# A change to a kernel

A Trainium2 kernel in Tile for eight cores. Each change is traced through the code before it is run; then its result is given, and at the end why.

## The inputs

From the reference program:

~~~python
D_MODEL = 1024
BATCH = 1
SEQ = 512
DEPTH = 2
N_MIXERS = 2
N_Q_HEADS = 16
N_KV_HEADS = 2
HEAD_DIM = 64
QKV_DIM = (N_Q_HEADS + 2 * N_KV_HEADS) * HEAD_DIM
WINDOW = 128
ATTN_BLOCK = 128
N_REL_BUCKETS = 32
REL_MAX_DISTANCE = 128
CONV_DIM = D_MODEL
CONV_WIDTH = 3
N_GROUPS = 4
EXPERTS_PER_GROUP = 8
N_EXPERTS = N_GROUPS * EXPERTS_PER_GROUP
TOP_K_IN_GROUP = 2
EXPERT_FF = 512
MOE_BLOCK = 128
RMS_EPS = 1e-5
N_ATTN_LAYERS = (DEPTH + 1) // 2
N_CONV_LAYERS = DEPTH // 2
kernel_name = "hybrid_swa_shortconv_hmoe"
_drawn_inputs = setup_float32
def setup_float32(seed: int = 0) -> dict:
    key = jax.random.key(0)
    ks = jax.random.split(key, 24)
    f32 = jnp.float32
    nrm = lambda k, shape, s: (jax.random.normal(k, shape, f32) * s)
    D = D_MODEL
    return {
        "x": nrm(ks[0], (BATCH, SEQ, D), 1.0),
        "norm_mix": 1.0 + nrm(ks[1], (DEPTH, D), 0.02),
        "norm_ffn": 1.0 + nrm(ks[2], (DEPTH, D), 0.02),
        "final_norm": 1.0 + nrm(ks[3], (D,), 0.02),
        "rel_bias": nrm(ks[4], (N_REL_BUCKETS, N_Q_HEADS), 0.5),
        "attn_w_qkv": nrm(ks[5], (N_ATTN_LAYERS, D, QKV_DIM), D ** -0.5),
        "attn_b_qkv": nrm(ks[6], (N_ATTN_LAYERS, QKV_DIM), 0.02),
        "attn_w_o": nrm(ks[7], (N_ATTN_LAYERS, N_Q_HEADS * HEAD_DIM, D), (N_Q_HEADS * HEAD_DIM) ** -0.5),
        "attn_b_o": nrm(ks[8], (N_ATTN_LAYERS, D), 0.02),
        "attn_sinks": nrm(ks[9], (N_ATTN_LAYERS, N_Q_HEADS), 1.0),
        "conv_w_in": nrm(ks[10], (N_CONV_LAYERS, D, 3 * CONV_DIM), D ** -0.5),
        "conv_w": nrm(ks[11], (N_CONV_LAYERS, CONV_WIDTH, CONV_DIM), CONV_WIDTH ** -0.5),
        "conv_w_out": nrm(ks[12], (N_CONV_LAYERS, CONV_DIM, D), CONV_DIM ** -0.5),
        "moe_w_group": nrm(ks[13], (DEPTH, D, N_GROUPS), D ** -0.5),
        "moe_b_group": nrm(ks[14], (DEPTH, N_GROUPS), 0.01),
        "moe_w_expert": nrm(ks[15], (DEPTH, D, N_EXPERTS), D ** -0.5),
        "moe_b_expert": nrm(ks[16], (DEPTH, N_EXPERTS), 0.01),
        "moe_w_gate_up": nrm(ks[17], (DEPTH, N_EXPERTS, D, 2 * EXPERT_FF), D ** -0.5),
        "moe_w_down": nrm(ks[18], (DEPTH, N_EXPERTS, EXPERT_FF, D), EXPERT_FF ** -0.5),
    }
def setup_float32(seed=0):
    import zlib
    import numpy as np
    out = dict(_drawn_inputs(seed))
    spreads = {}
    factors = {}
    for name, (base, spread) in spreads.items():
        noise = np.random.default_rng([zlib.crc32(name.encode()), seed]).standard_normal(out[name].shape)
        drawn = base * np.exp(spread * noise) if base else spread * noise
        out[name] = __import__('jax').numpy.asarray(drawn.astype(out[name].dtype))
    for name, factor in factors.items():
        out[name] = (out[name] * factor).astype(out[name].dtype)
    return out
def setup_inputs():
    return {k: jnp.asarray(v).astype(jnp.bfloat16) for k, v in setup_float32(0).items()}
~~~

## The kernel

This version passes the check below. Parts that the changes do not touch are left out, as marked.

~~~python
import numpy as np
import concourse.bass as bass
from concourse import mybir
from concourse.replica_groups import get_cc_xor_peer_info
BF = mybir.dt.bfloat16
HF = mybir.dt.float16
F32 = mybir.dt.float32
ALU = mybir.AluOpType
ACTF = mybir.ActivationFunctionType
AX = mybir.AxisListType
ALL = [list(range(8))]
CAP = 64
EPS = 1e-5
WARM = {"b": 3, "o": 3, "a": 4, "g0": 12, "g1": 12, "s": 3, "h": 3, "z": 4, "xc": 7, "y": 4}
POINTS = {
    "o0": (2, 1), "o1": (0, 1), "x0": (6, 1), "g0": (0, 1), "c00": (5, 1), "c01": (1, 1),
    "xc": (6, 1), "y0": (13, 1), "y1": (0, 1), "x1": (6, 1), "g1": (0, 1), "c10": (0, 0), "c11": (0, 0),
}
def input_shard_spec():
    r = ("core_a", "core_b", "hbm")
    return {
        "conv_w": (None, None, r),
    }
def _bucket_onehot():
    oh = np.zeros((33, 383), np.float32)
    for j in range(383):
        d = 255 - j
        if 0 <= d < 128:
            if d < 16:
                b = d
            else:
                b = 16 + int(np.float32(np.log(np.float32(d) / np.float32(16))) / np.float32(np.log(128 / 16)) * np.float32(16))
                b = min(b, 31)
            oh[b, j] = 1.0
        else:
            oh[32, j] = 1.0
    return oh
def _consts():
    p = np.arange(128)
    ident = np.eye(128)
    j2 = (p[:, None] % 64 == p[None, :] % 64) * 1.0
    u = (p[:, None] < 64) * (p[:, None] < (p[None, :] % 64)) * 1.0
    ones = np.ones((128, 128))
    iota = np.tile(np.repeat(np.arange(64.0), 4)[None, :], (128, 1))
    return np.concatenate([ident, j2, u, ones, iota], axis=1).astype(np.float16), np.concatenate([ident, ident[::-1]], axis=1)
def kernel(tc, ins, outs):
    import ml_dtypes
    nc = tc.nc
    V, A, P, T, G = nc.vector, nc.scalar, nc.sync, nc.tensor, nc.gpsimd
    out = outs[0][0]
    x_in = ins["x"][0]
    ch, cb = _consts()
    cst_d = nc.inline_tensor(ch, name="cst_d")
# ... lines 54 to 56 left out
    with contextlib.ExitStack() as es:
# ... lines 58 to 63 left out
        dp = es.enter_context(tc.tile_pool(name="dp", bufs=1, space=bass.MemoryType.DRAM))
        half = cp.tile([128, 1], F32, name="half")
        V.memset(half[:], -0.5)
        def order(later_, earlier):
            tc.add_manual_dep(
                later_.ins, earlier.ins.name,
                mybir.DependencyInfo(mybir.DependencyClass.NoSync, mybir.DependencyReason.SCHED_ONLY),
                reason="keep this order on the engine")
            return later_
        def rsqrt(o, i):
            ms = sp.tile([128, 1], F32, name="ms")
            V.tensor_scalar(ms[:], i, EPS, None, ALU.add)
            G.tensor_tensor(o, ms[:], half[:], op=ALU.pow)
        def ps(shape=(128, 512), dt=F32):
            return pp.tile(list(shape), dt, name="ps", tag="ps")
        cst = cp.tile([128, 768], HF, name="cst")
        cstb = cp.tile([128, 256], BF, name="cstb")
        rows = cp.tile([37, 128], BF, name="rows")
        rowm = cp.tile([16, 128], BF, name="rowm")
        oh = cp.tile([33, 384], BF, name="oh", tag="oh")
        rb = cp.tile([33, 16], BF, name="rb")
        V.memset(rb[32:33, :], -1e30)
        A.dma_start(out=cstb[:], in_=cstb_d[:])
        warm = cp.tile([128, 1], F32, name="warm")
        A.activation(warm[:], half[:], ACTF.Exp)
        A.dma_start(out=rowm[:], in_=ins["norm_mix"][:, :].rearrange("l (c p) -> (l c) p", p=128))
        G.dma_start(out=rb[0:32, :], in_=ins["rel_bias"][:, :])
        G.dma_start(out=oh[:, 0:383], in_=oh_d[:])
        def warmup(n, rhs, lhs, behind=None):
            pw = ps()
            w = rhs.free_size()
            for _ in range(n):
                mm = T.matmul(pw[:, 0:w], lhs, rhs, start=True, stop=True)
                if behind is not None:
                    order(mm, behind)
        gpid = G.partition_id()
        x = b8.tile([128, 4, 1024], BF, name="x", tag="b8")
# ... lines 101 to 111 left out
        sink = cp.tile([128, 2], BF, name="sink")
        G.dma_start(out=sink[:], in_=ins["attn_sinks"][:, bass.ds(gpid * 2, 2)].partition_broadcast(128))
        wqkv = ins["attn_w_qkv"][0].rearrange("(c p) n -> p c n", p=128)
        wqkv_t = wm.tile([128, 8, 384], BF, name="wqkv_t", tag="qkv")
# ... lines 116 to 121 left out
        def follow(ins_):
            if tail:
                order(ins_, tail[0])
            tail[:] = [ins_]
        def need(n):
            feed(n - nfed[0])
        def feed(n):
            for _ in range(max(0, min(n, len(stream)))):
                if small:
                    small.pop(0)()
                dst, src = stream.pop(0)
                ins_ = P.dma_start(out=dst(), in_=src)
                nfed[0] += 1
                deps = [prev[-4].ins.name] if len(prev) >= 4 else []
                if gate:
                    deps.append(gate.pop().ins.name)
                for d in deps:
                    tc.add_manual_dep(
                        ins_.ins, d,
                        mybir.DependencyInfo(mybir.DependencyClass.Sync, mybir.DependencyReason.DATA),
                        reason="pace the weight stream")
                follow(ins_)
                prev.append(ins_)
        def point(name, inst):
            n, held = POINTS[name]
            feed(n)
            gate[:] = [inst] if held else []
        def lazy(shape, name, tag, pool):
            box = []
            def get():
                if not box:
                    box.append(pool.tile(shape, BF, name=name, tag=tag))
                return box[0]
            return get
        def queue_wide(get, dram):
            src = dram.rearrange("(c p) n -> p c n", p=128)
            for c in range(8):
                stream.append((lambda c=c: get()[:, c, :], src[:, c, :]))
        wo = sp.tile([128, 1024], BF, name="wo", tag="hT", bufs=1)
        stream.append((lambda: wo[:], ins["attn_w_o"][0, bass.ds(pid * 128, 128), :]))
        def queue_experts(l):
            W = [(lazy([128, 8, 1024], "gu", "gu", wp), lazy([128, 4, 1024], "dn", "dn", wp)) for _ in range(4)]
            def gu(e):
                queue_wide(W[e][0], ins["moe_w_gate_up"][l, bass.ds(pid * 4 + e, 1)].rearrange("o k n -> (o k) n"))
            def dn(e, cs):
                dv = ins["moe_w_down"][l, bass.ds(pid * 4 + e, 1)].rearrange("o k n -> (o k) n").rearrange("(c p) n -> p c n", p=128)
                for c in cs:
                    stream.append((lambda c=c: W[e][1]()[:, c, :], dv[:, c, :]))
            def dnq(e, q):
                dv = ins["moe_w_down"][l, bass.ds(pid * 4 + e, 1)].rearrange("o k n -> (o k) n").rearrange("(c p) (f q n) -> p c f q n", p=128, f=2, q=2)
                for f in range(2):
                    stream.append((lambda f=f: W[e][1]()[:].rearrange("p c (f q n) -> p c f q n", f=2, q=2)[:, :, f, q, :], dv[:, :, f, q, :]))
# ... lines 174 to 184 left out
        bv = cp.tile([128, 64], BF, name="bv")
        xo = cp.tile([128, 512], BF, name="xo", tag="scr")
        bo = cp.tile([33, 1024], BF, name="bo")
        wr8 = cp.tile([128, 2, 36], BF, name="wr8")
        bes = []
        def later(o, i):
            small.append(lambda: follow(P.dma_start(out=o, in_=i)))
        ident = cst[:, 0:128]
# ... lines 193 to 196 left out
        identf = cp.tile([128, 128], F32, name="identf")
        jf = cp.tile([128, 128], F32, name="jf")
        ends = {}
        def seq(e, inst):
            if e in ends:
                order(inst, ends[e])
            ends[e] = inst
            return inst
        ssa = cp.tile([128, 4], F32, name="ssa")
        ssb = cp.tile([128, 4], F32, name="ssb")
        rs = cp.tile([128, 4], F32, name="rs")
        junk = cp.tile([128, 512], BF, name="junk")
        junk2 = cp.tile([128, 512], HF, name="junk2")
        wz = cp.tile([128, 512], HF, name="wz", tag="scr2")
# ... lines 211 to 213 left out
        rsb = cp.tile([16, 384], BF, name="rsb")
        G.memset(rsb[:], 0.0)
        ones16 = cp.tile([128, 128], HF, name="ones16", tag="oA")
        G.memset(ones16[:], 1.0)
        gmix = cp.tile([128, 16], F32, name="gmix")
        xnT = b8.tile([128, 8, 512], HF, name="xnT", tag="b8")
        pg_, pr = ps((128, 16), BF), ps()
        for t in range(4):
# ... lines 222 to 225 left out
            for c in range(8):
                mm = seq("T", T.transpose(pts[c // 2][:, c % 2, t * 128:(t + 1) * 128], x[:, t, c * 128:(c + 1) * 128], identb))
            seq("A", A.activation(junk[:, 0:512], x[:, t, 0:512], ACTF.Square, scale=1.0 / 32, accum_out=ssa[:, t:t + 1]))
            seq("V", V.scalar_tensor_tensor(junk2[:], x[:, t, 512:1024], 1.0 / 1024, x[:, t, 512:1024], ALU.mult, ALU.mult, accum_out=ssb[:, t:t + 1]))
            if t == 2:
                seq("V", V.tensor_copy(gmix[:], pg_[:]))
        pq, pk, pv = ps(), ps(), ps((128, 4, 128))
        def evac(c):
            pt = pts[c // 2][:, c % 2, :]
            if c not in (2, 3, 6):
                seq("V", V.tensor_scalar(xnT[:, c, :], pt, gmix[:, c:c + 1], None, ALU.mult))
            else:
                seq("A", A.activation(xnT[:, c, :], pt, ACTF.Copy, scale=gmix[:, c:c + 1]))
        for c in (0, 2, 1, 3):
            evac(c)
        seq("V", V.scalar_tensor_tensor(ssa[:], ssa[:], EPS, ssb[:], ALU.add, ALU.add))
        G.tensor_tensor(rs[:], ssa[:], half[:].to_broadcast([128, 4]), op=ALU.pow)
        seq("V", V.tensor_copy(rsb[:, 0:383], pr[0:16, 0:383]))
        for c in (4, 6, 5, 7):
            evac(c)
        warmup(WARM["b"], wz[:], wz[:, 0:128], behind=mm)
        rd = dp.tile([16, 384], BF, name="rd")
        follow(P.dma_start(out=cst[:, 0:256], in_=cst_d[:, 0:256]))
        feed(3)
        follow(P.dma_start(out=rd[:], in_=rsb[:]))
        feed(3)
        bias = cp.tile([128, 2, 256], BF, name="bias", tag="bias")
        for h in range(2):
            row = rd[bass.ds(pid * 2 + h, 1), :]
            src = bass.AP(tensor=row.tensor, offset=row.offset, ap=[[1, 128], [1, 256]])
            follow(P.dma_start(out=bias[:, h, :], in_=src))
        later(bv[:], bq[:, bass.ds(kvo + 1152, 64)].partition_broadcast(128))
        later(cst[:, 256:768], cst_d[:, 256:768])
        for l in range(2):
            later(wr8[:, l, 0:4], ins["moe_w_group"][l, bass.ds(pid * 128, 128), :])
            later(wr8[:, l, 4:36], ins["moe_w_expert"][l, bass.ds(pid * 128, 128), :])
        for f in range(2):
            fs = slice(f * 64, f * 64 + 64)
            later(xo[fs, :], x_in[bass.ds(pid * 64, 64), f * 512:(f + 1) * 512])
        later(bo[0:1, :], ins["attn_b_o"][:, :])
        later(bo[32:33, :], ins["final_norm"].rearrange("(o n) -> o n", o=1))
        for l in range(2):
            be = cp.tile([128, 36], BF, name=f"be{l}")
            later(be[:, 0:4], ins["moe_b_group"][l:l + 1, :].partition_broadcast(128))
            later(be[:, 4:36], ins["moe_b_expert"][l:l + 1, :].partition_broadcast(128))
            bes.append(be)
        feed(9)
        for i, c in enumerate((0, 2, 1, 3, 4, 6, 5, 7)):
            seq("T", T.matmul(pq[:], wq[:, c, :], xnT[:, c, :], start=(i == 0), stop=(i == 7)))
        dg = cp.tile([128, 4, 128], HF, name="dg", tag="h_b")
        for t in range(4):
            seq("V", V.tensor_scalar(dg[:, t, :], ident, rs[:, t:t + 1], None, ALU.mult))
        pR = ps()
        seq("T", T.matmul(pR[:], ones16[:], dg[:].rearrange("p t n -> p (t n)"), start=True, stop=True))
        rall = cp.tile([128, 512], F32, name="rall", tag="h_a")
        seq("A", A.activation(rall[:], pR[:], ACTF.Copy))
        pt = ps((128, 512), BF)
        seq("T", T.transpose(pt[:, 0:37], rows[:], identb[0:37, 0:37]))
        gcols = cp.tile([128, 38], F32, name="gcols")
        seq("V", V.tensor_copy(gcols[:, 16:37], pt[:, 16:37]))
        seq("V", V.tensor_scalar(gcols[:, 37:38], gcols[:, 35:36], 0.125, None, ALU.mult))
        G.tensor_copy(identf[:], ident)
        G.tensor_copy(jf[:], cst[:, 128:256])
        for c in range(8):
            for d in range(2):
# ... lines 291 to 294 left out
        qT = cp.tile([128, 512], HF, name="qT", tag="qT")
        kT = cp.tile([128, 514], HF, name="kT", tag="kT")
        qs = sp.tile([128, 512], F32, name="qs", tag="y")
        ks_ = sp.tile([128, 512], F32, name="ks", tag="y")
        nsink = cp.tile([128, 2, 2], F32, name="nsink")
        for i in range(2):
            cs = slice(i * 256, i * 256 + 256)
            seq("V", V.scalar_tensor_tensor(qs[:, cs], pq[:, cs], 0.125, rall[:, cs], ALU.mult, ALU.mult))
            seq("A", A.activation(qT[:, cs], qs[:, cs], ACTF.Identity, bias=gcols[:, 37:38]))
        vs = sp.tile([128, 4, 64], F32, name="vs", tag="th")
        for t in range(4):
            seq("A", A.activation(vs[:, t, :], pv[:, t, 0:64], ACTF.Copy, scale=rs[:, t:t + 1]))
        v = cp.tile([128, 4, 65], HF, name="v")
        V.memset(v[:, :, 64:65], 1.0)
# ... lines 309 to 311 left out
            seq("V", V.tensor_tensor(ks_[:, cs], pk[:, cs], rall[:, cs], op=ALU.mult))
            seq("V", V.tensor_scalar(kT[:, cs], ks_[:, cs], gcols[:, 36:37], None, ALU.add))
        seq("V", V.tensor_scalar(nsink[:], sink[:].unsqueeze(2).to_broadcast([128, 2, 2]), -1.0, None, ALU.mult))
# ... lines 315 to 327 left out
        oT = cp.tile([128, 512], HF, name="oT", tag="oT")
        es_ = cp.tile([128, 2, 2, 2], F32, name="es_")
        den = cp.tile([128, 2, 2, 2], F32, name="den")
        pos = [ps((128, 2, 2, 65)) for _ in range(2)]
        pbs = {}
        for pr_ in range(2):
            for h in range(2):
                s = sc[h, pr_]
                nm = sp.tile([128, 2], F32, name="nm", bufs=4)
                if pr_ == 0:
                    seq("V", V.tensor_reduce(nm[:, 0:1], s[:, 0, 128:256], axis=AX.X, op=ALU.max, negate=True))
                    seq("V", V.tensor_reduce(nm[:, 1:2], s[:, 1, :], axis=AX.X, op=ALU.max, negate=True))
                else:
                    seq("V", V.tensor_reduce(nm[:], s[:], axis=AX.X, op=ALU.max, negate=True))
                seq("V", V.tensor_tensor(nm[:], nm[:], nsink[:, h, :], op=ALU.min))
                G.tensor_tensor(es_[:, pr_, h, :], nm[:], nsink[:, h, :], op=ALU.subtract)
                pb = sp.tile([128, 2, 256], HF, name="pb", bufs=4)
# ... lines 345 to 350 left out
        def pv_of(pr_, h, eng):
# ... lines 352 to 354 left out
            pT = sp.tile([128, 4, 128], HF, name="pT", bufs=3)
# ... lines 356 to 361 left out
                seq("V", V.tensor_copy(pT[:, f0:, :], pt[:, f0:, :]))
            pts[h, pr_] = pT
        def pos_of(pr_, h):
            pT = pts[h, pr_]
            for bb in range(2):
                blk = pr_ * 2 + bb
                kbs = [1] if blk == 0 else [0, 1]
                for kb in kbs:
                    seq("T", T.matmul(pos[pr_][:, bb, h, :], pT[:, bb * 2 + kb, :], v[:, blk - 1 + kb, :], start=(kb == kbs[0]), stop=(kb == 1)))
        def norm_of(pr_):
            seq("V", V.tensor_tensor(den[:, pr_], pos[pr_][:, :, :, 64].rearrange("p b h -> p h b"), es_[:, pr_], op=ALU.add))
            seq("V", V.reciprocal(den[:, pr_], den[:, pr_]))
            on = sp.tile([128, 2, 2, 64], HF, name="on")
            seq("V", V.tensor_tensor(on[:], pos[pr_][:, :, :, 0:64], den[:, pr_].rearrange("p h b -> p b h").unsqueeze(3).to_broadcast([128, 2, 2, 64]), op=ALU.mult))
            return on
        def oT_of(pr_, on):
            pt = ps((128, 2, 128), HF)
            for bb in range(2):
                seq("T", T.transpose(pt[:, bb, :], on[:, bb].rearrange("p h d -> p (h d)"), ident))
            seq("A", A.activation(oT[:, pr_ * 256:(pr_ + 1) * 256], pt[:].rearrange("p b q -> p (b q)"), ACTF.Copy))
        pv_of(0, 0, "V")
        pv_of(0, 1, "V")
# ... lines 384 to 390 left out
        oT_of(0, on0)
        warmup(WARM["a"], wz[:, 0:256], wz[:, 0:128], behind=ends["T"])
        on1 = norm_of(1)
        oT_of(1, on1)
        nex = [0]
        def exchange(dst, src, behind=None, **kw):
            nex[0] += 1
            with tc.collective(replica_groups=ALL, shared_outs=[dst], sems=1, stream=f"x{nex[0]}") as cc:
                (recv,) = cc.sems
                if behind is not None:
                    go = sp.tile([128, 1], F32, name="go")
                    tc.add_manual_dep(
                        G.memset(go[:], 0.0).ins, behind.ins.name,
                        mybir.DependencyInfo(mybir.DependencyClass.Sync, mybir.DependencyReason.DATA),
                        reason="send behind the weights")
                inc = cc.remote_dma_broadcast_einops(dst, src, remote_sem=recv, **kw)
                cc.wait_inc(recv, inc, acquire=[dst])
        wra = cp.tile([128, 8, 72], BF, name="wra")
        exchange(wra[:], wr8[:].rearrange("p l n -> p (l n)"), repeat="R p f -> S p R f")
        wrf = []
        for l in range(2):
            w = cp.tile([128, 8, 36], F32, name=f"wrf{l}")
            G.tensor_tensor(w[:], wra[:, :, l * 36:(l + 1) * 36], gcols[:, 16 + 8 * l:24 + 8 * l].unsqueeze(2).to_broadcast([128, 8, 36]), op=ALU.mult)
            wrf.append(w)
        need(1)
        def project(name, lhs, w):
            part = b8.tile([128, 2, 8, 256], HF, name="part", tag="b8")
            rcv = b8.tile([128, 2, 8, 256], HF, name="rcv", tag="b8")
            wv_ = w[:].rearrange("p (f q n) -> p f q n", f=2, q=2)
            for k in range(2):
                for i in range(4):
                    pc = ps((128, 2, 256))
                    for r in range(2):
                        for f in range(2):
                            mm = T.matmul(pc[f * 64:f * 64 + 64, r, :], lhs[:, (2 * i + r) * 64:(2 * i + r) * 64 + 64], wv_[:, f, k, :], start=True, stop=True)
                    if i % 2 == 0:
                        A.activation(part[:, k, 2 * i:2 * i + 2, :], pc[:], ACTF.Copy)
                    else:
                        last = V.tensor_copy(part[:, k, 2 * i:2 * i + 2, :], pc[:])
                exchange(rcv[:, k], part[:, k], rearrange="R p S f -> S p R f")
                point(f"{name}{k}", last)
            return rcv, mm
        orcv, last_mm = project("o", oT, wo)
        warmup(WARM["o"], oT[:], ident, behind=last_mm)
        diag = cp.tile([128, 3, 128], HF, name="diag", tag="oh")
        for j in range(3):
            G.tensor_scalar(diag[:, j, :], ident, gcols[:, 32 + j:33 + j], None, ALU.mult)
        def add_square(o, s1, psum, res, keep=None):
            cut = 256 if isinstance(psum, list) else 320
            for k in range(2):
                ks = slice(0, cut) if k == 0 else slice(cut, 512)
                pk_ = psum[k][:, 0:256] if isinstance(psum, list) else psum[:, ks]
                if keep is None:
                    V.tensor_tensor(o[:, ks], pk_, res[:, ks], op=ALU.add)
                else:
                    V.scalar_tensor_tensor(o[:, ks], pk_, keep[:], res[:, ks], ALU.mult, ALU.add)
                if k == 0:
                    A.activation(junk[:, ks], o[:, ks], ACTF.Square, scale=1.0 / 32, accum_out=s1[:, k:k + 1])
                else:
                    V.scalar_tensor_tensor(junk2[:, 0:512 - cut], o[:, ks], 1.0 / 1024, o[:, ks], ALU.mult, ALU.mult, accum_out=s1[:, k:k + 1])
        def rstd_of(s1):
            pj = ps()
            for k in range(2):
                T.matmul(pj[:, 0:1], jf[:], s1[:, k:k + 1], start=(k == 0), stop=(k == 1))
            r1 = sp.tile([128, 1], F32, name="r1")
            rsqrt(r1[:], pj[:, 0:1])
            return r1
        h = cp.tile([128, 512], F32, name="h", tag="h_a")
        s1 = sp.tile([128, 2], F32, name="s1")
        phh = [ps(), ps()]
        for k in range(2):
            for f in range(2):
                T.matmul(phh[k][f * 64:f * 64 + 64, 0:256], ones[0:1, 0:64], bo[0:1, f * 512 + k * 256:f * 512 + k * 256 + 256], start=True, stop=False)
        for k in range(2):
            for R in range(8):
                mm = T.matmul(phh[k][:, 0:256], ident, orcv[:, k, R, :], start=False, stop=(R == 7))
        add_square(h, s1, phh, xo)
        def dense(l, h, xn2, gt):
            xT = sp.tile([128, 4, 2, 64], HF, name="xT", tag="xgT", bufs=1)
            pt = ps((128, 4, 128), HF)
            for j in range(4):
                T.transpose(pt[:, j, :], xn2[:, j * 128:(j + 1) * 128], ident)
            V.tensor_tensor(xT[:], pt[:].rearrange("p j (f t) -> p j f t", f=2),
                            gcols[:, 16 + 8 * l:24 + 8 * l].rearrange("p (f j) -> p j f", f=2).unsqueeze(3).to_broadcast([128, 4, 2, 64]), op=ALU.mult)
            gh = sp.tile([128, 32], F32, name="sel")
            V.tensor_scalar(gh[:], gt[:], 0.5, None, ALU.mult)
            with tc.For_i(0, 32, 1) as e:
                guv = ins["moe_w_gate_up"][l, bass.ds(e, 1)].rearrange("o (c p) n -> p (o c) n", p=128)
                dnv = ins["moe_w_down"][l, bass.ds(e, 1)].rearrange("o (c p) n -> p (o c) n", p=128)
                pe = ps((128, 8, CAP))
                for c2 in range(4):
                    wb = sp.tile([128, 2, 1024], BF, name="wb", tag=("S", "Sg")[c2 % 2], bufs=1)
                    P.dma_start(out=wb[:], in_=guv[:, 2 * c2:2 * c2 + 2, :])
                    for i in range(2):
                        c = 2 * c2 + i
                        for f in range(8):
                            T.matmul(pe[:, f, :], wb[:, i, f * 128:(f + 1) * 128], xT[:, c % 4, c // 4, :], start=(c == 0 and f == 0), stop=(c == 7 and f == 7))
                th = sp.tile([128, 4, CAP], F32, name="th")
                A.activation(th[:], pe[:, 0:4, :], ACTF.Tanh, scale=0.5)
                gg = sp.tile([128, 4, CAP], F32, name="gg")
                V.scalar_tensor_tensor(gg[:], th[:], 1.0, pe[:, 0:4, :], ALU.add, ALU.mult)
                a = sp.tile([128, 4, CAP], HF, name="a", bufs=4)
                V.tensor_tensor(a[:], gg[:], pe[:, 4:8, :], op=ALU.mult)
                py = ps()
                for c2 in range(2):
                    wb = sp.tile([128, 2, 1024], BF, name="wb", tag=("S", "Sg")[c2 % 2], bufs=1)
                    P.dma_start(out=wb[:], in_=dnv[:, 2 * c2:2 * c2 + 2, :])
                    for i in range(2):
                        k = 2 * c2 + i
                        for f in range(2):
                            T.matmul(py[f * 64:f * 64 + 64, :], a[:, k, :], wb[:, i, f * 512:(f + 1) * 512], start=(k == 0), stop=(k == 3))
                V.scalar_tensor_tensor(h[:], py[:], gh[:, bass.ds(e, 1)], h[:], ALU.mult, ALU.add)
        def moe(l, h, s1, W):
            hT = sp.tile([128, 4, 128], F32, name="hT", bufs=1)
            for j in range(0, 4, 2):
                pt = ps((128, 2, 128))
                for i in range(2):
                    T.transpose(pt[:, i, :], h[:, (j + i) * 128:(j + i + 1) * 128], identf[:])
                A.activation(hT[:, j:j + 2], pt[:], ACTF.Copy)
            r1 = rstd_of(s1)
            xn2 = sp.tile([128, 512], HF, name="xn2", tag="xn2", bufs=1)
            xa = b8.tile([128, 2, 8, 256], HF, name="xa", tag="b8")
            pl = ps()
            for i, c in enumerate((0, 4, 1, 5, 2, 6, 3, 7)):
                for d in range(2):
                    router_mm = T.matmul(pl[d * 64:d * 64 + 64, 0:36], hT[:, c % 4, (c // 4) * 64:(c // 4) * 64 + 64], wrf[l][:, c, :], start=(i == 0), stop=(i == 7))
            lg = sp.tile([128, 36], F32, name="lg")
            first = A.activation(xn2[:, 0:256], h[:, 0:256], ACTF.Copy, scale=r1[:])
            exchange(xa[:, 0], xn2[:, 0:256], repeat="R p f -> S p R f")
            point(f"x{l}", first)
            V.scalar_tensor_tensor(lg[:], pl[:, 0:36], r1[:], bes[l][:], ALU.mult, ALU.add)
            ngm = sp.tile([128, 1], F32, name="ngm")
            V.tensor_reduce(ngm[:], lg[:, 0:4], axis=AX.X, op=ALU.max, negate=True)
            ge = sp.tile([128, 4], F32, name="ge")
            gs = sp.tile([128, 1], F32, name="gs")
            A.activation(ge[:], lg[:, 0:4], ACTF.Exp, bias=ngm[:], accum_out=gs[:])
            V.reciprocal(gs[:], gs[:])
            gmask = sp.tile([128, 4], F32, name="gmask")
            V.tensor_scalar(gmask[:], lg[:, 0:4], ngm[:], 0.0, ALU.add, ALU.is_lt)
            em = sp.tile([128, 4, 8], F32, name="em")
            V.scalar_tensor_tensor(em[:], gmask[:].unsqueeze(2).to_broadcast([128, 4, 8]), -1e30, lg[:, 4:36].rearrange("p (g e) -> p g e", g=4), ALU.mult, ALU.add)
            emf = em[:].rearrange("p g e -> p (g e)")
            t8 = sp.tile([128, 8], F32, name="t8")
            V.max(t8[:], emf)
            mk = sp.tile([128, 32], HF, name="mk")
            V.tensor_scalar(mk[:], emf, t8[:, 1:2], None, ALU.is_ge)
            msk = sp.tile([128, 8, 4], HF, name="msk")
            exchange(msk[:], mk[:], rearrange="R p (S e) -> S p R e")
            nm1 = sp.tile([128, 1], F32, name="nm1")
            nm_i = V.tensor_scalar(nm1[:], t8[:, 0:1], -1.0, None, ALU.mult)
            second = V.tensor_scalar(xn2[:, 256:512], h[:, 256:512], r1[:], None, ALU.mult)
            order(second, nm_i)
            exchange(xa[:, 1], xn2[:, 256:512], repeat="R p f -> S p R f")
            ex = sp.tile([128, 32], F32, name="ex")
            A.activation(ex[:], emf, ACTF.Exp, bias=nm1[:])
            sel = sp.tile([128, 32], F32, name="sel")
            den2 = sp.tile([128, 1], F32, name="den2")
            V.scalar_tensor_tensor(sel[:], emf, t8[:, 1:2], ex[:], ALU.is_ge, ALU.mult, accum_out=den2[:])
            gt = sp.tile([128, 32], F32, name="gt")
            V.reciprocal(den2[:], den2[:])
            last = V.tensor_scalar(gt[:], sel[:], den2[:], gs[:], ALU.mult, ALU.mult)
            g4 = sp.tile([128, 8, 4], F32, name="g4")
            exchange(g4[:], gt[:], rearrange="R p (S e) -> S p R e")
            point(f"g{l}", last)
            warmup(WARM[f"g{l}"], cst[:, 0:512], ident, behind=router_mm)
            pp_ = ps((128, 8, 4))
            T.matmul(pp_[:], umat, msk[:], start=True, stop=False)
            for R in range(7):
                n = 7 - R
                mm = T.matmul(pp_[:, R + 1:, :], ones[0:64, :], msk[0:64, R:R + 1, :].to_broadcast([64, n, 4]), start=False, stop=(R == 6))
            pc_ = ps()
            for R in range(8):
                mm = T.matmul(pc_[:, 0:4], ones[0:64, :], msk[0:64, R, :], start=(R == 0), stop=(R == 7))
            warmup(WARM["s"], cst[:, 0:512], ident, behind=mm)
            t1 = sp.tile([128, 8, 4], F32, name="t1")
            V.scalar_tensor_tensor(t1[:], pp_[:], 1.0, msk[:], ALU.add, ALU.mult)
            posm = sp.tile([128, 8, 4], HF, name="posm")
            V.tensor_scalar(posm[:], t1[:], -1.0, None, ALU.add)
            S = sp.tile([128, 8, CAP, 4], HF, name="S", tag="S", bufs=1)
# ... lines 570 to 572 left out
            Sg = sp.tile([64, 8, 4, CAP], HF, name="Sg", tag="Sg", bufs=1)
            g4h = sp.tile([128, 8, 4], HF, name="g4h")
# ... lines 575 to 578 left out
            xgT = sp.tile([128, 8, 4, CAP], HF, name="xgT", tag="xgT", bufs=1)
            for j in range(4):
                pg = [ps(), ps()]
                for R in range(8):
                    for f in range(2):
                        hs = slice(f * 64, f * 64 + 64)
                        T.matmul(pg[f][:, 0:256], xa[hs, j // 2, R, (j % 2) * 128:(j % 2) * 128 + 128], S[hs, R].rearrange("p s e -> p (s e)"), start=(R == 0), stop=(R == 7))
                gc = 16 + 8 * l + j
                A.activation(xgT[:, j], pg[0][:, 0:256].rearrange("p (s e) -> p e s", e=4), ACTF.Copy, scale=gcols[:, gc:gc + 1])
                V.tensor_scalar(xgT[:, 4 + j], pg[1][:, 0:256].rearrange("p (s e) -> p e s", e=4), gcols[:, gc + 4:gc + 5], None, ALU.mult)
            cnt = sp.tile([128, 1], F32, name="cnt")
            V.tensor_reduce(cnt[:], pc_[:, 0:4], axis=AX.X, op=ALU.max)
            cnts = sp.tile([128, 8, 1], F32, name="cnts")
            exchange(cnts[:], cnt[:], repeat="R p f -> S p R f")
            cmx = sp.tile([128, 1], F32, name="cmx")
            V.tensor_reduce(cmx[:], cnts[:].rearrange("p r o -> p (r o)"), axis=AX.X, op=ALU.max)
            keep = sp.tile([128, 1], F32, name="keep")
            V.tensor_scalar(keep[:], cmx[:], CAP + 0.5, None, ALU.is_lt)
            over = sp.tile([128, 1], mybir.dt.int32, name="over")
            sgT, ys, acts = [], [], {}
            def up(e):
                gu = W[e][0]()
                a = sp.tile([128, 4, CAP], HF, name="a", bufs=4)
                for s_ in range(2):
                    pe = ps((128, 4, CAP))
                    for i, f in enumerate((2 * s_, 2 * s_ + 1, 4 + 2 * s_, 5 + 2 * s_)):
                        for n, c in enumerate((0, 4, 1, 5, 2, 6, 3, 7)):
                            T.matmul(pe[:, i, :], gu[:, c, f * 128:(f + 1) * 128], xgT[:, c, e, :], start=(n == 0), stop=(n == 7))
                    th = sp.tile([128, 2, CAP], F32, name="th")
                    A.activation(th[:], pe[:, 0:2, :], ACTF.Tanh, scale=0.5)
                    gg = sp.tile([128, 2, CAP], F32, name="gg")
                    V.scalar_tensor_tensor(gg[:], th[:], 1.0, pe[:, 0:2, :], ALU.add, ALU.mult)
                    V.tensor_tensor(a[:, 2 * s_:2 * s_ + 2, :], gg[:], pe[:, 2:4, :], op=ALU.mult)
                acts[e] = a
            def sel_t(pair):
                pt = ps((128, 8, 64), HF)
                for R in range(8):
                    T.transpose(pt[:, R, :], Sg[:, R, 2 * pair:2 * pair + 2, :].rearrange("p e s -> p (e s)"), ident[0:64, 0:64])
                sg = sp.tile([128, 8, 64], HF, name="sgT")
                V.tensor_copy(sg[:], pt[:])
                sgT.append(sg)
            yt = [sp.tile([128, 2, 2, 256], HF, name="y") for _ in range(2)]
            def down(pair, q, behind=None):
                py = ps((128, 2, 256))
                for k in range(4):
                    for i in range(2):
                        wd = W[2 * pair + i][1]()[:, k, :].rearrange("p (f q n) -> p f q n", f=2, q=2)
                        mm = T.matmul(py[i * 64:i * 64 + 64], acts[2 * pair + i][:, k, :], wd[:, :, q, :], start=(k == 0), stop=(k == 3))
                        if behind is not None:
                            order(mm, behind)
                if q == 0 or pair == 1:
                    A.activation(yt[pair][:, q], py[:], ACTF.Copy)
                else:
                    V.tensor_copy(yt[pair][:, q], py[:])
                return mm
            h2 = cp.tile([128, 512], F32, name=f"h2_{l}", tag="h_b")
            s2 = sp.tile([128, 2], F32, name="s1")
            rcvs = []
            mm_of = []
            def new_exchange(rcv=None):
                part = b8.tile([128, 2, 8, 256], HF, name="part", tag="b8")
                if rcv is None:
                    rcv = b8.tile([128, 2, 8, 256], HF, name="rcv", tag="b8")[:]
                rcvs.append((part, rcv))
            def combine(k):
                part = rcvs[-1][0]
                pcs = [ps((128, 2, 256)) for _ in range(4)]
                for p_ in range(2):
                    for i in range(4):
                        for r in range(2):
                            for f in range(2):
                                mm = T.matmul(pcs[i][f * 64:f * 64 + 64, r, :], sgT[p_][:, 2 * i + r, :], yt[p_][:, k, f, :], start=(p_ == 0 and r == 0), stop=(p_ == 1 and r == 1))
                                if p_ == 0 and mm_of:
                                    order(mm, mm_of[0])
                mm_of[:] = [mm]
                for i in range(4):
                    if i % 2 == 0:
                        A.activation(part[:, k, 2 * i:2 * i + 2, :], pcs[i][:], ACTF.Copy)
                    else:
                        last = V.tensor_copy(part[:, k, 2 * i:2 * i + 2, :], pcs[i][:])
                return last
            def send(k, last):
                part, rcv = rcvs[-1]
                exchange(rcv[:, k], part[:, k], rearrange="R p S f -> S p R f")
                point(f"c{l}{k}", last)
            def total(n, k):
                for R in range(8):
                    mm = T.matmul(pr2[k][:, 0:256], ident, rcvs[n][1][:, k, R, :],
                             start=(n == 0 and R == 0), stop=(n == len(rcvs) - 1 and R == 7))
                return mm
            base = 1 if l == 0 else 56
            need(base + 8)
            up(0)
# ... lines 672 to 675 left out
            if l == 1:
                last_ = wm.tile([128, 2, 2, 8, 256], BF, name="last", tag="wo")
                order(G.memset(last_[:, 0], 0.0), last_sg)
                fa.extend([last_[:, 0, k] for k in range(2)])
            need(base + 24)
            down(0, 0)
            down(0, 1)
            need(base + 32)
            up(2)
            need(base + 40)
            up(3)
            need(base + 48)
            new_exchange(last_[:, 1].bitcast(HF) if l == 1 else None)
            for k in range(2):
                mm_of[:] = [down(1, k, mm_of[0] if mm_of else None)]
                last = combine(k)
                send(k, last)
            if l == 1:
                warmup(7, cst[:, 0:512], ident, behind=mm_of[0])
            order(V.tensor_scalar(over[:], cmx[:], CAP + 0.5, None, ALU.is_gt), last)
            flag = nc.values_load(over[0:1, 0:1], min_val=0, max_val=1)
            with tc.If(flag > 0, preferred_fallthrough_block=False):
                dense(l, h, xn2, gt)
            pr2 = [ps(), ps()]
            for n in range(len(rcvs)):
                for k in range(2):
                    mm = total(n, k)
            if l == 0:
                warmup(WARM["h"], cst[:, 0:512], ident, behind=mm)
            add_square(h2, s2, pr2, h, keep)
            return h2, s2, r1
        cin_get = lazy([128, 8, 3, 128], "cin", "qkv", wm)
        wout = wm.tile([128, 1024], BF, name="wout", tag="wo")
        wci = ins["conv_w_in"][0].rearrange("(c p) n -> p c n", p=128)
        for k in range(3):
            for c in range(2):
                cs = slice(c * 4, c * 4 + 4)
                stream.append((lambda k=k, cs=cs: cin_get()[:, cs, k, :], wci[:, cs, bass.ds(pid * 128 + k * 1024, 128)]))
        stream.append((lambda: wout[:], ins["conv_w_out"][0, bass.ds(pid * 128, 128), :]))
        W1 = queue_experts(1)
        fa = []
        h2, s1, r0 = moe(0, h, s1, W0)
        fg = cp.tile([128, 512], BF, name="fg", tag="bias")
        pfg = ps()
        for f in range(2):
            T.matmul(pfg[f * 64:f * 64 + 64, :], ones[32:33, 0:64], bo[32:33, f * 512:(f + 1) * 512], start=True, stop=True)
        A.activation(fg[:], pfg[:], ACTF.Copy)
        xc = sp.tile([128, 512], HF, name="xn2", tag="xn2", bufs=1)
        ir0 = sp.tile([128, 1], F32, name="ir0")
        V.reciprocal(ir0[:], r0[:])
        xca = b8.tile([128, 2, 8, 256], HF, name="xca", tag="b8")
        pts = [ps((128, 2, 2, 64), HF) for _ in range(2)]
        for k in range(2):
            ks = slice(k * 256, k * 256 + 256)
            V.tensor_scalar(xc[:, ks], h2[:, ks], r0[:], None, ALU.mult)
            for j in range(2):
                xc_mm = T.transpose(pts[k][:, j].rearrange("p f t -> p (f t)"), xc[:, (2 * k + j) * 128:(2 * k + j + 1) * 128], ident)
        xcT = [cp.tile([128, 2, 2, 64], HF, name=f"xcT{k}", tag="oT") if k == 0 else sp.tile([128, 2, 2, 64], HF, name="xcT", tag="fo0", bufs=1) for k in range(2)]
        for k in range(2):
            last = V.tensor_tensor(xcT[k][:], pts[k][:], gmix[:, 8:16].rearrange("p (f j) -> p j f", f=2)[:, 2 * k:2 * k + 2, :].unsqueeze(3).to_broadcast([128, 2, 2, 64]), op=ALU.mult)
            exchange(xca[:, k], xcT[k][:].rearrange("p j f t -> p (j f t)"), repeat="R p f -> S p R f")
        point("xc", last)
        r1 = rstd_of(s1)
        ratio = sp.tile([128, 1], F32, name="ratio")
        V.tensor_tensor(ratio[:], r1[:], ir0[:], op=ALU.mult)
        ratios = sp.tile([128, 8, 1], F32, name="ratios")
        exchange(ratios[:], ratio[:], repeat="R p f -> S p R f")
        warmup(WARM["xc"], cst[:, 0:512], ident, behind=xc_mm)
        need(56)
        cin = cin_get()
        gates = [ps((128, 8, 64)) for _ in range(3)]
        for half_ in range(2):
            for k in (1, 2, 0):
                if half_ == 1 and k == 2:
                    dr = sp.tile([64, 8, 64], HF, name="dr", tag="sgT")
# ... lines 751 to 761 left out
        ra2 = sp.tile([128, 512], F32, name="ra2", tag="y")
        A.activation(ra2[:], pR[:], ACTF.Square)
        ra = sp.tile([128, 512], F32, name="ra", tag="y")
        A.activation(ra[:], pR[:], ACTF.Copy)
        cgs = cp.tile([128, 512], F32, name="cgs", tag="scr2")
        V.tensor_tensor(cgs[:], cg, ra2[:], op=ALU.mult)
        z = cp.tile([128, 514], HF, name="z", tag="kT")
# ... lines 769 to 773 left out
        bgs = cp.tile([128, 512], F32, name="bgs", tag="h_a")
        V.tensor_tensor(bgs[:], bg, ra[:], op=ALU.mult)
        yc = cp.tile([128, 512], HF, name="yc", tag="qT")
        last = V.tensor_tensor(yc[:], pcv[:], bgs[:], op=ALU.mult)
# ... lines 778 to 783 left out
        h3 = cp.tile([128, 512], F32, name="h3", tag="h_a")
        s1 = sp.tile([128, 2], F32, name="s1")
        add_square(h3, s1, pho, h2)
        h4, s1, _ = moe(1, h3, s1, W1)
        hg = sp.tile([128, 512], F32, name="hg", tag="y")
# ... lines 789 to 793 left out
        for k in range(2):
            fo.append(sp.tile([128, 256], BF, name=f"fo{k}", bufs=1))
# ... lines 796 to 816 left out
~~~

## The check

Each version is built for the chip and then run in the instruction-level simulator with its race detector on. The run must end, and the outputs must be finite and agree with the reference within bounds. A version can fail by a data race, a semaphore race, a deadlock, NaN or inf, wrong values, a read of memory that it has not written, or a refusal by the build. The simulator fills memory that was never written with NaN and refuses most reads of bytes that still belong to an earlier tile. Tile gives a tile its slot at its first write; tiles of one tag take their slots in the order in which the code first writes them, while other ready work may be reordered; a deadlock over slots is found when the kernel is built.

## Change 1, to the kernel above

~~~diff
--- before.py
+++ after.py
@@ -11,7 +11,7 @@
 ALL = [list(range(8))]
 CAP = 64
 EPS = 1e-5
-WARM = {"b": 3, "o": 3, "a": 4, "g0": 12, "g1": 12, "s": 3, "h": 3, "z": 4, "xc": 7, "y": 4}
+WARM = {"b": 3, "o": 3, "a": 4, "g0": 9, "g1": 9, "s": 3, "h": 3, "z": 4, "xc": 7, "y": 4}
 POINTS = {
     "o0": (2, 1), "o1": (0, 1), "x0": (6, 1), "g0": (0, 1), "c00": (5, 1), "c01": (1, 1),
     "xc": (6, 1), "y0": (13, 1), "y1": (0, 1), "x1": (6, 1), "g1": (0, 1), "c10": (0, 0), "c11": (0, 0),
@@ -263,12 +263,12 @@
             fs = slice(f * 64, f * 64 + 64)
             later(xo[fs, :], x_in[bass.ds(pid * 64, 64), f * 512:(f + 1) * 512])
         later(bo[0:1, :], ins["attn_b_o"][:, :])
-        later(bo[32:33, :], ins["final_norm"].rearrange("(o n) -> o n", o=1))
         for l in range(2):
             be = cp.tile([128, 36], BF, name=f"be{l}")
             later(be[:, 0:4], ins["moe_b_group"][l:l + 1, :].partition_broadcast(128))
             later(be[:, 4:36], ins["moe_b_expert"][l:l + 1, :].partition_broadcast(128))
             bes.append(be)
+        later(bo[32:33, :], ins["final_norm"].rearrange("(o n) -> o n", o=1))
         feed(9)
         for i, c in enumerate((0, 2, 1, 3, 4, 6, 5, 7)):
             seq("T", T.matmul(pq[:], wq[:, c, :], xnT[:, c, :], start=(i == 0), stop=(i == 7)))
@@ -413,6 +413,13 @@
             G.tensor_tensor(w[:], wra[:, :, l * 36:(l + 1) * 36], gcols[:, 16 + 8 * l:24 + 8 * l].unsqueeze(2).to_broadcast([128, 8, 36]), op=ALU.mult)
             wrf.append(w)
         need(1)
+        def evac2(part, k, i, pc):
+            if i % 2 == 0:
+                return A.activation(part[:, k, 2 * i:2 * i + 2, :], pc[:], ACTF.Copy)
+            if i == 1:
+                return V.tensor_copy(part[:, k, 2:4, :], pc[:])
+            V.tensor_copy(part[:, k, 6, :], pc[:, 0, :])
+            return A.activation(part[:, k, 7, :], pc[:, 1, :], ACTF.Copy)
         def project(name, lhs, w):
             part = b8.tile([128, 2, 8, 256], HF, name="part", tag="b8")
             rcv = b8.tile([128, 2, 8, 256], HF, name="rcv", tag="b8")
@@ -423,10 +430,7 @@
                     for r in range(2):
                         for f in range(2):
                             mm = T.matmul(pc[f * 64:f * 64 + 64, r, :], lhs[:, (2 * i + r) * 64:(2 * i + r) * 64 + 64], wv_[:, f, k, :], start=True, stop=True)
-                    if i % 2 == 0:
-                        A.activation(part[:, k, 2 * i:2 * i + 2, :], pc[:], ACTF.Copy)
-                    else:
-                        last = V.tensor_copy(part[:, k, 2 * i:2 * i + 2, :], pc[:])
+                    last = evac2(part, k, i, pc)
                 exchange(rcv[:, k], part[:, k], rearrange="R p S f -> S p R f")
                 point(f"{name}{k}", last)
             return rcv, mm
@@ -516,8 +520,6 @@
                     router_mm = T.matmul(pl[d * 64:d * 64 + 64, 0:36], hT[:, c % 4, (c // 4) * 64:(c // 4) * 64 + 64], wrf[l][:, c, :], start=(i == 0), stop=(i == 7))
             lg = sp.tile([128, 36], F32, name="lg")
             first = A.activation(xn2[:, 0:256], h[:, 0:256], ACTF.Copy, scale=r1[:])
-            exchange(xa[:, 0], xn2[:, 0:256], repeat="R p f -> S p R f")
-            point(f"x{l}", first)
             V.scalar_tensor_tensor(lg[:], pl[:, 0:36], r1[:], bes[l][:], ALU.mult, ALU.add)
             ngm = sp.tile([128, 1], F32, name="ngm")
             V.tensor_reduce(ngm[:], lg[:, 0:4], axis=AX.X, op=ALU.max, negate=True)
@@ -533,9 +535,11 @@
             t8 = sp.tile([128, 8], F32, name="t8")
             V.max(t8[:], emf)
             mk = sp.tile([128, 32], HF, name="mk")
-            V.tensor_scalar(mk[:], emf, t8[:, 1:2], None, ALU.is_ge)
+            mk_i = V.tensor_scalar(mk[:], emf, t8[:, 1:2], None, ALU.is_ge)
             msk = sp.tile([128, 8, 4], HF, name="msk")
             exchange(msk[:], mk[:], rearrange="R p (S e) -> S p R e")
+            exchange(xa[:, 0], xn2[:, 0:256], repeat="R p f -> S p R f")
+            point(f"x{l}", mk_i)
             nm1 = sp.tile([128, 1], F32, name="nm1")
             nm_i = V.tensor_scalar(nm1[:], t8[:, 0:1], -1.0, None, ALU.mult)
             second = V.tensor_scalar(xn2[:, 256:512], h[:, 256:512], r1[:], None, ALU.mult)
@@ -595,7 +599,7 @@
             keep = sp.tile([128, 1], F32, name="keep")
             V.tensor_scalar(keep[:], cmx[:], CAP + 0.5, None, ALU.is_lt)
             over = sp.tile([128, 1], mybir.dt.int32, name="over")
-            sgT, ys, acts = [], [], {}
+            sgT, acts, up_mm = [], {}, []
             def up(e):
                 gu = W[e][0]()
                 a = sp.tile([128, 4, CAP], HF, name="a", bufs=4)
@@ -603,7 +607,7 @@
                     pe = ps((128, 4, CAP))
                     for i, f in enumerate((2 * s_, 2 * s_ + 1, 4 + 2 * s_, 5 + 2 * s_)):
                         for n, c in enumerate((0, 4, 1, 5, 2, 6, 3, 7)):
-                            T.matmul(pe[:, i, :], gu[:, c, f * 128:(f + 1) * 128], xgT[:, c, e, :], start=(n == 0), stop=(n == 7))
+                            up_mm[:] = [T.matmul(pe[:, i, :], gu[:, c, f * 128:(f + 1) * 128], xgT[:, c, e, :], start=(n == 0), stop=(n == 7))]
                     th = sp.tile([128, 2, CAP], F32, name="th")
                     A.activation(th[:], pe[:, 0:2, :], ACTF.Tanh, scale=0.5)
                     gg = sp.tile([128, 2, CAP], F32, name="gg")
@@ -640,22 +644,25 @@
                 if rcv is None:
                     rcv = b8.tile([128, 2, 8, 256], HF, name="rcv", tag="b8")[:]
                 rcvs.append((part, rcv))
+            def combine_of(pcs, k, p_, blocks):
+                for i in blocks:
+                    for r in range(2):
+                        for f in range(2):
+                            mm = T.matmul(pcs[i][f * 64:f * 64 + 64, r, :], sgT[p_][:, 2 * i + r, :], yt[p_][:, k, f, :], start=(p_ == 0 and r == 0), stop=(p_ == 1 and r == 1))
+                            if mm_of:
+                                order(mm, mm_of[0])
+                mm_of[:] = [mm]
             def combine(k):
                 part = rcvs[-1][0]
                 pcs = [ps((128, 2, 256)) for _ in range(4)]
-                for p_ in range(2):
-                    for i in range(4):
-                        for r in range(2):
-                            for f in range(2):
-                                mm = T.matmul(pcs[i][f * 64:f * 64 + 64, r, :], sgT[p_][:, 2 * i + r, :], yt[p_][:, k, f, :], start=(p_ == 0 and r == 0), stop=(p_ == 1 and r == 1))
-                                if p_ == 0 and mm_of:
-                                    order(mm, mm_of[0])
-                mm_of[:] = [mm]
+                if k == 0:
+                    mm_of[:] = [up_mm[0]]
+                    combine_of(pcs, k, 0, (0, 1))
+                mm_of[:] = [down(1, k, mm_of[0])]
+                combine_of(pcs, k, 0, (2, 3) if k == 0 else range(4))
+                combine_of(pcs, k, 1, range(4))
                 for i in range(4):
-                    if i % 2 == 0:
-                        A.activation(part[:, k, 2 * i:2 * i + 2, :], pcs[i][:], ACTF.Copy)
-                    else:
-                        last = V.tensor_copy(part[:, k, 2 * i:2 * i + 2, :], pcs[i][:])
+                    last = evac2(part, k, i, pcs[i])
                 return last
             def send(k, last):
                 part, rcv = rcvs[-1]
@@ -687,19 +694,18 @@
             need(base + 48)
             new_exchange(last_[:, 1].bitcast(HF) if l == 1 else None)
             for k in range(2):
-                mm_of[:] = [down(1, k, mm_of[0] if mm_of else None)]
                 last = combine(k)
                 send(k, last)
+            pr2 = [ps(), ps()]
             if l == 1:
-                warmup(7, cst[:, 0:512], ident, behind=mm_of[0])
+                mm = total(0, 0)
+                warmup(4, cst[:, 0:512], ident, behind=mm)
             order(V.tensor_scalar(over[:], cmx[:], CAP + 0.5, None, ALU.is_gt), last)
             flag = nc.values_load(over[0:1, 0:1], min_val=0, max_val=1)
             with tc.If(flag > 0, preferred_fallthrough_block=False):
                 dense(l, h, xn2, gt)
-            pr2 = [ps(), ps()]
-            for n in range(len(rcvs)):
-                for k in range(2):
-                    mm = total(n, k)
+            for k in range(l, 2):
+                mm = total(0, k)
             if l == 0:
                 warmup(WARM["h"], cst[:, 0:512], ident, behind=mm)
             add_square(h2, s2, pr2, h, keep)
~~~

### Trace

1. The hunks in order.
 - `WARM` g0 and g1 drop from 12 to 9, so fewer matmuls go into a scratch `ps` bank.
 - The `final_norm` load into `bo[32:33]` moves behind the four `be` loads in `small`.
 - `evac2` is new. Block 3 is split: V copies `pc[:, 0, :]` and A copies `pc[:, 1, :]`. It returns the A instruction. `project` uses it.
 - In `moe`, the `xa[:, 0]` exchange and `point(f"x{l}", ...)` move behind the `msk` exchange, with gate `mk_i`.
 - `ys` goes and `up_mm` comes.
 - `combine` takes in `down(1, k)` and splits its matmuls through `combine_of`.
 - `pr2` moves before the `If`. For l = 1, `total(0, 0)` runs before it. The warmup drops from 7 to 4. The remaining totals are `range(l, 2)`.

2. Warmup counts. `warmup` writes `pw`, each matmul with `start=True, stop=True`, and nothing reads `pw`. A smaller positive count still writes the tile, so no value changes.

3. The moved `point` raises a question: are `bes[0]` bytes written before `lg` reads them? `feed` pops one `small` entry per streamed weight. The printed entries are bv, cst, wr8 four times, xo twice, and bo row 0, which make nine. Then come be0 group, be0 expert, be1 group, be1 expert and final_norm, fourteen in all.
 - `feed(9)` pops the first nine, up to bo row 0. The two `feed(3)` calls come before the first printed `later`, so they take none of these.
 - `need(1)` asks for a non-positive count. `point("o0")` has count 2, so entries 10 and 11 pop. In the new order these are exactly both halves of be0. In the old order entry 10 was final_norm and only half of be0 would have been loaded, so the two moves belong together.
 - `point("o1")` feeds 0. `lg` then reads `bes[0][:]`, and both DMAs precede it in code, so Tile draws the dependence. Columns 0:4 and 4:36 cover all 36.
 - `point("x0")` then feeds 6: be1 group, be1 expert and final_norm leave, and `small` is empty. `bes[1]` is read in the second `moe`, and `bo[32:33]` at `pfg` after the first one. Both are written earlier.
 - The stream is long enough: `need(base + 48)` with base 1 implies 49 entries, and 6 + 9 + 2 + 6 = 23 of those are used by x0.

 The margin at be0 is zero entries, but it holds. Part of `queue_experts` and the definition of `small` are left out; the printed counts settle this.

4. Does the later x point create a cycle through `gate`? `point` feeds first and then sets the gate, so `mk_i` gates the next feed only. `point("g0")` feeds 0 and overwrites the gate with its own `last`. The `mk_i` gate is never consumed there. The six x0 DMAs take the gate of o1, an A evacuation in `project`, which depends on nothing later on P. `lg` waits for be0, fed at o0 under pacing from earlier DMAs only. No loop.

5. Does swapping the exchanges upset semaphores or b8 slots? Each exchange has its own `stream=f"x{nex[0]}"` and one `recv`. The swap is in code common to all eight cores, so every core numbers msk first and xa second. `xa` is first written by its exchange; between the old and the new place no other b8 tile is first written, so slot order in that tag stays part, rcv, xa. `xn2[:, 0:256]` is written by `first` before it is sent. The two xa halves write disjoint parts of `xa` and are both read only at `pg`. `first` is now an unused name only.

6. `evac2` shapes: `part[:, k, 6, :]` is [128, 256] and `pc[:, 0, :]` is [128, 256] of fp32. Block 1 writes 2:4, blocks 0 and 2 write 0:2 and 4:6, and block 3 writes 6 and 7. All eight are covered. The suspicion is a PSUM collision: V and A read one bank, and the Trainium skill, PSUM page, says even two reads of different engines in the same bank and quadrant collide. Both reads are of one tile, and Tile serializes two engines' accesses to one bank within a tensor. The semaphore for the send covers both writers of `part`, since `exchange` reads the whole `part[:, k]`. Reads are fp32 from PSUM and writes go to SBUF, so the operands are legal.

7. `last` is now an A instruction. As a gate it carries a Sync dependence to a P DMA, which may cross engines. In `order(V.tensor_scalar(over...), last)` it becomes a NoSync SCHED_ONLY edge from A to V, where formerly both were V. Does correctness rest on that edge? `over` reads `cmx`, whose data dependence is separate, and `flag` reads `over`. The edge only shapes the schedule and runs from earlier code to later. Nothing printed forbids it, though the builder's treatment of a cross-engine NoSync edge is not visible; it is a residual doubt.

8. `combine` by hand, k = 0. `up_mm[0]` is the last matmul of `up(3)`. `combine_of(pcs, 0, 0, (0, 1))` writes `pcs[0]` and `pcs[1]` from `sgT[0]` and `yt[0][:, 0]`, made by `down(0, 0)`. The `sel_t` calls lie in the left-out lines; the old code read `sgT[0]` and `sgT[1]` at the same stage.
 - Then `down(1, 0)` writes `yt[1][:, 0]`; blocks 2 and 3 of pair 0 follow, then pair 1 for all four.
 - Per bank: r = 0, f = 0 and 1 with start clear their own quadrant pairs; r = 1 meets clear bits and overwrites; p_ = 1 adds; stop falls at p_ = 1, r = 1. This is the former sequence in each bank, and `py` is another tile, so no `first_mm` clears an open group.
 - For k = 1, `down(1, 1)` follows the last matmul of k = 0, then pair 0 over `range(4)`, then pair 1. `yt[0][:, 1]` comes from `down(0, 1)`.
 - Every `order` edge points to an earlier T matmul; `mm_of` is reset only after the loops of `combine_of`, so no self edge arises.

9. PSUM slots. First-write order for k = 0 is pcs0, pcs1, py, pcs2, pcs3: five tiles live at most, against eight banks (the pool line is left out). `py` is emptied by A (`pair == 1`) and depends only on work before it. For k = 1 the next five need banks released by `up`, `py` and the first evacuation, all fed by earlier T work. No slot waits for a later release.

10. `total(0, 0)` before the `If` at l = 1. `rcvs` has one entry, so start is at R = 0 and stop at R = 7: the group closes before the branch. It reads `rcvs[0][1][:, 0]`, acquired by its exchange, which every core sends unconditionally. `pr2[0]` stays live across the `If`; `dense` needs pt, pe and py besides, which fits. `dense` alters `h`, not `pr2`. After it, `range(1, 2)` gives `total(0, 1)`; for l = 0, `range(0, 2)` gives both. `pr2[1]` thus is written before `add_square` in both layers, and `mm` exists for the l = 0 warmup. `ys` has no printed use.

11. Weighing. The riskiest new access is `lg` reading `bes[0]` ahead of the moved point; it is closed by `"o0": (2, 1)` together with final_norm queued last. The shared-bank read in `evac2` is ordered by Tile. What remains is the cross-engine schedule edge and the unseen pool sizes. The forecast is that the version builds, ends and agrees with the reference.

Verdict before the run: it passes the check (chance of passing: 86 in 100).

### Result

The version passed the check.

## Why change 1 passed

A near version read memory that it had not written, or went out of bounds:

~~~text
concourse.bass_interp.WorkerFailure: Worker process crashed during simulation: 1 (exit code 1), 2 (exit code 1), 3 (exit code 1), 4 (exit code 1), 5 (exit code 1), 6 (exit code 1), 7 (exit code 1), 8 (exit code 1)
Worker 1 raised RuntimeError: Attempt to read data for sbuf tensor be0_255 (id: 36) accessed memory that's partially uninitialized
(The other workers' errors are in this exception's `raised`, and on stderr.)
~~~

From that version to this one:

~~~diff
--- before.py
+++ after.py
@@ -264,5 +264,4 @@
             later(xo[fs, :], x_in[bass.ds(pid * 64, 64), f * 512:(f + 1) * 512])
         later(bo[0:1, :], ins["attn_b_o"][:, :])
-        later(bo[32:33, :], ins["final_norm"].rearrange("(o n) -> o n", o=1))
         for l in range(2):
             be = cp.tile([128, 36], BF, name=f"be{l}")
@@ -270,4 +269,5 @@
             later(be[:, 4:36], ins["moe_b_expert"][l:l + 1, :].partition_broadcast(128))
             bes.append(be)
+        later(bo[32:33, :], ins["final_norm"].rearrange("(o n) -> o n", o=1))
         feed(9)
         for i, c in enumerate((0, 2, 1, 3, 4, 6, 5, 7)):
~~~

The risk is the first read of `bes[0]`. `feed` pops one entry of `small` per weight DMA. The printed entries before the bias loads are nine: `bv`, one `cst`, four `wr8`, two `xo` and `bo[0:1]`; `feed(9)` takes them. `need(1)` feeds nothing, `point("o0")` feeds 2 and `point("o1")` feeds 0, so eleven leave before `moe(0, ...)` emits `V.scalar_tensor_tensor(lg[:], pl[:, 0:36], r1[:], bes[l][:], ...)`. Change 1 moves `point(f"x{l}", ...)`, whose feed is 6, behind that read.

With `final_norm` queued last, entries ten and eleven are `be[:, 0:4]` and `be[:, 4:36]` of layer 0, which fill all 36 columns. In the near version entry ten is `final_norm` and entry eleven `be[:, 0:4]`, so the load of columns 4 to 35 still waits in `small` when the read by `lg` is traced. The message agrees: `be0_255` is "partially uninitialized". The two versions differ only in that queue position.

In the kernel before the change the old order was safe because the x0 point, whose feed of 6 took the three entries still in `small`, preceded `lg`. The deciding rule comes from the code's counts and the message: a read traced ahead of its write has nothing to wait for. `final_norm` and `bes[1]` leave at x0, ahead of their reads.

On a chip. No chip run of this version is shown, and a pass in the simulator leaves that open.

The trace in hindsight. The forecast was right. Step 3 decided it: nine entries, then two at o0, and 23 stream entries used by x0, all confirmed on recount; its 49 is not proved by `need`, since `feed` stops at the end of the stream and part of `queue_experts` is left out. It also derived the near version's half-loaded `be0`. Step 4 is false in "The six x0 DMAs take the gate of o1": `gate` holds one instruction and `gate.pop()` empties it, so only the first takes it. Step 8 is false in "`mm_of` is reset only after the loops of `combine_of`": `combine` also sets it from `up_mm[0]` and from `down(1, k, ...)`. Neither touches the verdict. The pass settles, for this build and simulator, step 7's cross-engine `order` edge and step 9's slots, which rested on the left-out pool line. Step 8's `sel_t` calls are left out too.

To carry over. When a call that drains a load queue moves behind a read, count the entries popped before that read in queue order, and check that every column of the tile read is among them.
